# A change to a kernel

A Trainium2 kernel in raw Bass. Each change is traced through the code before it is run; then its result is given, and at the end why.

## The inputs

From the reference program:

~~~python
D_MODEL = 1024
BATCH = 1
SEQ = 1024
DEPTH = 1
CTX_LEN = 256
GRID_W = 64
NORM_EPS = 1e-6
ROPE_BASE = 10000.0
Q_BLOCK = 128
GDN_HEADS = 4
GDN_DK = 128
GDN_DV = 128
GDN_CHUNK = 64
CONV_W = 5
GDN_WIDTH = GDN_HEADS * GDN_DV
GDN_QK = GDN_HEADS * GDN_DK
GDN_CONV_CH = 2 * GDN_QK + GDN_WIDTH
GDN_COLS = GDN_CONV_CH + GDN_WIDTH + 4 * GDN_HEADS
MLA_HEADS = 4
MLA_Q_RANK = 256
MLA_KV_RANK = 128
MLA_NOPE = 64
MLA_ROPE = 32
MLA_V = 64
MLA_WIDTH = MLA_HEADS * MLA_V
MLA_COLS = MLA_Q_RANK + MLA_KV_RANK + MLA_ROPE + MLA_WIDTH
MLA_SCALE = (MLA_NOPE + MLA_ROPE) ** -0.5
DIFF_HEADS = 4
DIFF_QK = 32
DIFF_V = 64
DIFF_WIDTH = DIFF_HEADS * DIFF_V
DIFF_QK_COLS = DIFF_HEADS * 2 * DIFF_QK
DIFF_COLS = 2 * DIFF_QK_COLS + 2 * DIFF_WIDTH
DIFF_SCALE = DIFF_QK ** -0.5
MIX_WIDTH = GDN_WIDTH + MLA_WIDTH + DIFF_WIDTH
IN_COLS = GDN_COLS + MLA_COLS + DIFF_COLS
kernel_name = 'hybrid_parallel_groups_dit_block'
_drawn_inputs = setup_inputs
def setup_inputs(seed: int = 0) -> dict:
    key = jax.random.key(seed)
    ks = jax.random.split(key, 20)
    L = DEPTH
    def nrm(k, shape, s):
        return jax.random.normal(k, shape, jnp.float32) * s
    dt = jnp.exp(jax.random.uniform(ks[11], (L, 2, GDN_HEADS), jnp.float32,
                                    minval=math.log(1e-3), maxval=math.log(1e-1)))
    return {
        'x': nrm(ks[0], (BATCH, SEQ, D_MODEL), 1.0),
        'c': nrm(ks[1], (BATCH, D_MODEL), 1.0),
        'ctx': nrm(ks[2], (BATCH, CTX_LEN, D_MODEL), 1.0),
        'c_ctx': nrm(ks[3], (D_MODEL,), 1.0),
        'ada_w': nrm(ks[4], (L, D_MODEL, 3 * D_MODEL), 0.5 * D_MODEL ** -0.5),
        'ada_b': nrm(ks[5], (L, 3 * D_MODEL), 0.01),
        'pre_gain': 1.0 + nrm(ks[6], (L, D_MODEL), 0.02),
        'post_gain': 1.0 + nrm(ks[7], (L, D_MODEL), 0.02),
        'w_in': nrm(ks[8], (L, D_MODEL, IN_COLS), D_MODEL ** -0.5),
        'gdn_conv': nrm(ks[9], (L, CONV_W, GDN_CONV_CH), CONV_W ** -0.5),
        'gdn_a_log': jnp.log(jax.random.uniform(ks[10], (L, 2, GDN_HEADS), jnp.float32, minval=1.0, maxval=16.0)),
        'gdn_dt_bias': dt + jnp.log(-jnp.expm1(-dt)),
        'gdn_out_gain': 1.0 + nrm(ks[12], (L, GDN_DV), 0.02),
        'mla_q_gain': 1.0 + nrm(ks[13], (L, MLA_Q_RANK), 0.02),
        'mla_w_uq': nrm(ks[14], (L, MLA_Q_RANK, MLA_HEADS * (MLA_NOPE + MLA_ROPE)), MLA_Q_RANK ** -0.5),
        'mla_kv_gain': 1.0 + nrm(ks[15], (L, MLA_KV_RANK), 0.02),
        'mla_w_ukv': nrm(ks[16], (L, MLA_KV_RANK, MLA_HEADS * (MLA_NOPE + MLA_V)), MLA_KV_RANK ** -0.5),
        'diff_lambda': nrm(ks[17], (L, 4, DIFF_QK), 0.1),
        'diff_sub_gain': 1.0 + nrm(ks[18], (L, DIFF_V), 0.02),
        'w_out': nrm(ks[19], (L, MIX_WIDTH, D_MODEL), MIX_WIDTH ** -0.5),
    }
def setup_inputs(seed=0):
    import zlib
    import numpy as np
    out = dict(_drawn_inputs(seed))
    spreads = {}
    factors = {'ada_b': 4.635,
     'pre_gain': 6.936,
     'post_gain': 8.0,
     'gdn_out_gain': 8.0,
     'mla_q_gain': 8.0,
     'mla_w_uq': 3.785,
     'mla_kv_gain': 8.0,
     'diff_lambda': 8.0,
     'diff_sub_gain': 8.0}
    for name, (base, spread) in spreads.items():
        noise = np.random.default_rng([zlib.crc32(name.encode()), seed]).standard_normal(out[name].shape)
        drawn = base * np.exp(spread * noise) if base else spread * noise
        out[name] = __import__('jax').numpy.asarray(drawn.astype(out[name].dtype))
    for name, factor in factors.items():
        out[name] = (out[name] * factor).astype(out[name].dtype)
    return out
~~~

## The kernel

This version passes the check below. Parts that the changes do not touch are left out, as marked.

~~~python
import math
from contextlib import ExitStack
import numpy as np
import concourse.bass as bass
from concourse import mybir
F32 = mybir.dt.float32
ALU = mybir.AluOpType
ACT = mybir.ActivationFunctionType
AX = mybir.AxisListType
P = 128
D = 1024
KD = D // P
LAT, CTX = 1024, 256
TOK = LAT + CTX
NT = TOK // P
NLAT = LAT // P
SEG = 512
H = 4
DK = 128
QK_COLS = H * DK
CONV_W = 5
EPS = 1e-6
GRID_W = 64
ROPE_BASE = 10000.0
MLA_NOPE, MLA_ROPE, MLA_V = 64, 32, 64
MLA_QK = MLA_NOPE + MLA_ROPE
MLA_SCALE = MLA_QK ** -0.5
Q_RANK, KV_RANK = 256, 128
DIFF_QK, DIFF_V = 32, 64
DIFF_SCALE = DIFF_QK ** -0.5
LAM_INIT = 0.8 - 0.6 * math.exp(0.0)
NEG = -1e30
GDN_TILES = ["misc"] + ["k"] * H + ["q"] * H + ["v"] * H
REST_TILES = ["za"] * 4 + ["cq"] * 2 + ["ckv"] + ["zb"] * 2 + ["dq"] * 2 + ["dk"] * 2 + ["dv"] * 2 + ["dz"] * 2
TILES = GDN_TILES + REST_TILES
LAT_ONLY = {"q", "za", "cq", "zb", "dq", "dz"}
W_RING = 3
GATES_AT = 7
KR0 = 64
LEVELS = [1 << i for i in range(7)]
COLS = {}
# ... lines 42 to 46 left out
NCOLS = _at
CONSTS = ["ident", "triu", "tril", "ones", "swap", "neg_f", "neg_b"] + [f"sib{b}" for b in LEVELS] + \
    [f"alt{b}" for b in LEVELS[1:]]
def segments(n):
    return [(s, min(SEG, n - s)) for s in range(0, n, SEG)]
def hybrid_block(nc, x, ctx_in, cols_d, const_d, rope_d, ada_w, w_in, w_uq, w_ukv, w_out, out):
    es = ExitStack()
    with es:
        def sb(name, shape):
            return es.enter_context(nc.sbuf_tensor(name, shape, F32))
        def sem(name):
            return es.enter_context(nc.semaphore(name))
        def need(eng, s, n):
            if n > 0:
                eng.wait_ge(s, n)
        ps = es.enter_context(nc.psum_tensor("ps", [P, 8, SEG], F32))
        hT_spill = nc.dram_tensor("hT_spill", [P, KD * TOK], F32, kind="Internal").ap()
        kr_spill = nc.dram_tensor("kr_spill", [MLA_ROPE, TOK], F32, kind="Internal").ap()
        cols = sb("cols", [P, NCOLS])
        const = sb("const", [P, len(CONSTS), P])
        GP = sb("GP", [P, D])
        ARENA_KB = 184
        arena = sb("arena", [P, ARENA_KB * 256])
        def view(kb, *shape):
            n = int(np.prod(shape))
            lo = int(kb * 256)
            assert lo + n <= ARENA_KB * 256
            v = arena[:, lo:lo + n]
            if len(shape) == 2:
                v = v.rearrange("p (a b) -> p a b", b=shape[1])
            if len(shape) == 3:
                v = v.rearrange("p (a b c) -> p a b c", b=shape[1], c=shape[2])
            return v
        def col(name, i=0, n=1):
            return cols[:, COLS[name][0] + i:COLS[name][0] + i + n]
        def cst(name):
            return const[:, CONSTS.index(name), :]
        def heads(ap):
            return ap.unsqueeze(1).broadcast_to([P, H, P])
        def per_head(ap):
            return ap.unsqueeze(2).broadcast_to([P, H, P])
        ident, ones = cst("ident"), cst("ones")
        small = sb("small", [P, 16 + 16 + 48 + 16 + 8 + 2 * NT + 6])
        _o = [0]
        def take(n):
            _o[0] += n
            return small[:, _o[0] - n:_o[0]]
        cs = take(16)
# ... lines 95 to 97 left out
        gp_col = take(8)
        ssq = take(NT)
        rstd = take(NT)
        eps_col = take(1)
        one_col = take(1)
        eps_q = take(1)
        eps_k = take(1)
        og_half = take(1)
        hT = view(0, KD, TOK)
        ada = [view(40 + 32 * i, KD, D) for i in range(3)]
        xin = view(136, 4, D)
        junk = view(152, D)
        gp_diag = view(156, KD, P)
        mod_row = view(160, D)
        w_ring = view(172, W_RING, KD, P)
        kT = view(40, H, TOK)
        qT = view(60, H, LAT)
# ... lines 115 to 117 left out
        RAW_W, CV_W = LAT + CTX + 8, LAT + CTX + 4
        CTX_RAW, CTX_CV = LAT + 6, LAT + 4
        def words(off, n):
            return arena[:, W0 + off:W0 + off + n]
# ... lines 122 to 129 left out
        def gate(i):
            lo = 16 * NT + i * 8 * NT
            return gates[:, lo:lo + 8 * NT].rearrange("p (c n) -> p c n", n=8)
        xa, na, en, sp, g_, beta, gam, tot, dtk, EG, EKD, GL, bek = [gate(i) for i in range(13)]
        ea = sb("ea", [P, 8])
        Q_all = view(0, NT, H * P)
        QK = view(116, 2 * NLAT, H * P)
        INVERSES = [[0, 1, 2, 3], [4, 5, 6, 7], [8, 9]]
        def inv_buf(b):
            return {"gbc": view(b, 8, P), "M": view(b, H, P), "N": view(b + 2, H, P), "tmp": view(b, H, P),
                    "At": view(b + 4, H, P), "E": view(b + 6, 8, P), "P": view(b + 6, H, P), "X": view(b + 8, H, P)}
        iv = [inv_buf(b) for b in (20, 30, 148, 158)]
        def inv_index(g, lev, s):
            return 6 * sum(len(q) for q in INVERSES[:g]) + lev * len(INVERSES[g]) + s
        S = view(20, 2, H * P)
        Sg = view(24, 2, H * P)
        R = view(28, 2, H * P)
# ... lines 147 to 179 left out
        NSET = NLAT * 3 * H
# ... lines 181 to 193 left out
        x_buf = view(126, 2, D)
        y_junk = view(134, D)
        yst = sb("yst", [P, 2 * NLAT])
        names = """cols_in const_in rope_in uq_in x_in0 x_in1 x_in2 x_in3 ada_in0 ada_in1 ada_in2 w_in0 w_in1 w_in2
        setup c_exp c_one c_rec c_silu ada_mm row_read mod_turn mod_add mod_A gp_done ssq_done rs_done xn_done xT_mm hT_dve hT_act
        diag_done gp_mm GP_done in_mm evac_done conv_step exp_done silu_done sq_done aux_mm aux_read rn_done
        fin_done pad_done misc_out spill spill_kr gt_d gt_a
# ... lines 201 to 205 left out
        qz_done sc_mm mx_done p_exp l_inv w_done wt_mm wt_ev_a wt_ev_d pv_mm pv_ev d_sqd d_red d_ln d_exp d_norm ot_mm mix_b
        wo_in y_mm y_sq y_ln y_exp y_scaled x2_in0 x2_in1 y_out0 y_out1 y_added""".split()
        sm = {n: sem(n) for n in names}
        x_in = [sm[f"x_in{i}"] for i in range(4)]
        ada_in = [sm[f"ada_in{i}"] for i in range(3)]
        w_in_s = [sm[f"w_in{i}"] for i in range(W_RING)]
        x2_in = [sm["x2_in0"], sm["x2_in1"]]
        y_out = [sm["y_out0"], sm["y_out1"]]
        xv = x.rearrange("(t p) d -> t p d", p=P)
        cv_d = ctx_in.rearrange("(t p) d -> t p d", p=P)
        out_v = out.rearrange("(t p) d -> t p d", p=P)
        NG = len(GDN_TILES)
        GROUPS = [(0, 4), (4, 4), (8, 2)]
        def ntok(kind):
            return LAT if kind in LAT_ONLY else TOK
# ... lines 221 to 235 left out
        AUX = aux_jobs()
        def aux_at(i, what):
            return [(j, a) for j, a in enumerate(AUX) if a[4] == i and a[0] in what]
        def head_of(t):
            return (t - 1) % H
        def y_of(t):
            kind = GDN_TILES[t]
            return {"q": lambda: qT[:, head_of(t), :], "k": lambda: kT[:, head_of(t), :],
                    "v": lambda: yv[t % 2]}[kind]()
        QKI = [t for t in range(NG) if GDN_TILES[t] in "qk"]
# ... lines 246 to 256 left out
        ROPED = [j for j, k in enumerate(REST_TILES) if k in ("dq", "dk")]
        ZT = [j for j, k in enumerate(REST_TILES) if k[0] == "z" or k == "dz"]
        CT = [j for j, k in enumerate(REST_TILES) if j not in ZT]
        order = [[8, 9] + list(range(8)), [9, 8] + list(range(7, -1, -1))]
        LATSTEP = [[m for m in range(20) if order[m % 2][m // 2] < NLAT]][0]
        UNITS = [(qb, u) for qb in range(NLAT) for i in range(H) for u in (i, H + i)]
        def sets_of(n):
            qb, u = UNITS[n]
            st = 3 * (qb * H + u % H)
            return [st] if u < H else [st + 1, st + 2]
        KSEG = segments(TOK)
        block = es.enter_context(nc.Block())
        @block.sync
        def _(sp):
            sp.dma_start(cols[:, :], cols_d).then_inc(sm["cols_in"], 16)
            sp.dma_start(ada[0], ada_w[0]).then_inc(ada_in[0], 16)
            for t in range(4):
                sp.dma_start(xin[:, t, :], xv[t]).then_inc(x_in[t], 16)
            sp.dma_start(const[:, :, :], const_d).then_inc(sm["const_in"], 16)
            sp.dma_start(ada[1], ada_w[1]).then_inc(ada_in[1], 16)
            for t in range(4, NT):
                sp.wait_ge(sm["xT_mm"], 8 * (t // 4))
                src = xv[t] if t < NLAT else cv_d[t - NLAT]
                sp.dma_start(xin[:, t % 4, :], src).then_inc(x_in[t % 4], 16)
                if t == 4:
                    sp.dma_start(w_ring[:, 0, :, :], w_in[0]).then_inc(w_in_s[0], 16)
                    sp.dma_start(ada[2], ada_w[2]).then_inc(ada_in[2], 16)
            for i in range(1, W_RING):
                sp.dma_start(w_ring[:, i, :, :], w_in[i]).then_inc(w_in_s[i], 16)
            for i in range(W_RING, NG):
                sp.wait_ge(sm["in_mm"], i - W_RING + 1)
                sp.dma_start(w_ring[:, i % W_RING, :, :], w_in[i]).then_inc(w_in_s[i % W_RING], 16)
            sp.wait_ge(sm["hT_dve"], 12)
            sp.wait_ge(sm["hT_act"], 12)
            sp.dma_start(hT_spill, arena[:, 0:KD * TOK]).then_inc(sm["spill"], 16)
            sp.wait_ge(sm["evac_done"], 1)
            sp.dma_start(kr_spill, misc[KR0:KR0 + MLA_ROPE, :]).then_inc(sm["spill_kr"], 16)
            for i in range(NG, NG + W_RING):
                sp.wait_ge(sm["in_mm"], min(i - W_RING + 1, NG))
                sp.dma_start(w_ring[:, i % W_RING, :, :], w_in[i]).then_inc(w_in_s[i % W_RING], 16)
            sp.wait_ge(sm["spill"], 16)
            sp.wait_ge(sm["spill_kr"], 16)
            sp.wait_ge(sm["ostat_d"], 1)
            sp.wait_ge(sm["s_upd"], 20)
            sp.wait_ge(sm["o1_done"], 16)
            sp.wait_ge(sm["oa_done"], 16)
            sp.dma_start(arena[:, 0:KD * TOK], hT_spill).then_inc(sm["hT_back"], 16)
            sp.dma_start(rope, rope_d).then_inc(sm["rope_in"], 16)
            sp.dma_start(krT[KR0:KR0 + MLA_ROPE, :], kr_spill).then_inc(sm["kr_back"], 16)
            sp.dma_start(uq_sb, w_uq).then_inc(sm["uq_in"], 16)
            sp.dma_start(ukv_sb, w_ukv).then_inc(sm["uq_in"], 16)
            for i in range(NG + W_RING, len(TILES)):
                sp.wait_ge(sm["in2_mm"], i - W_RING + 1 - NG)
                sp.dma_start(w_ring[:, i % W_RING, :, :], w_in[i]).then_inc(w_in_s[i % W_RING], 16)
            sp.wait_ge(sm["mq_done"], H)
            sp.wait_ge(sm["kr_done"], 1)
            sp.wait_ge(sm["mv_mm"], 5)
            sp.wait_ge(sm["mk_mm"], H)
            for k in range(KD):
                sp.dma_start(wo_sb[k], w_out[k]).then_inc(sm["wo_in"], 16)
            for t in range(NLAT):
                if t == 0:
                    sp.wait_ge(sm["wt_mm"], 3 * len(UNITS))
                if t >= 2:
                    sp.wait_ge(sm["y_added"], t - 1)
                sp.dma_start(x_buf[:, t % 2, :], xv[t]).then_inc(x2_in[t % 2], 16)
                if t >= 1:
                    sp.wait_ge(sm["y_added"], t)
                    sp.dma_start(out_v[t - 1], y_buf[:, (t - 1) % 2, :]).then_inc(y_out[(t - 1) % 2], 16)
            sp.wait_ge(sm["y_added"], NLAT)
            sp.dma_start(out_v[NLAT - 1], y_buf[:, (NLAT - 1) % 2, :]).then_inc(y_out[(NLAT - 1) % 2], 16)
            sp.wait_ge(y_out[0], 16 * (NLAT // 2))
            sp.wait_ge(y_out[1], 16 * (NLAT // 2))
        def wait_aux(pe, j):
            strict = "gates" in (AUX[j][0], AUX[j - 1][0], AUX[j - 2][0])
            need(pe, sm["aux_read"], j if strict else j - 1)
        def turn_x(pe, gi):
            t0, n = GROUPS[gi]
            for k in range(KD):
                q = gi * KD + k
                if k == 0:
                    pe.wait_ge(sm["const_in"], 16)
                    pe.wait_ge(sm["xn_done"], t0 + n)
                if q >= 4:
                    pe.wait_ge(sm["hT_dve"] if q % 2 == 0 else sm["hT_act"], (q - 4) // 2 + 1)
                for t in range(n):
                    last = nc.tensor.transpose(ps[:, 4 + q % 4, t * P:(t + 1) * P],
                                               xin[:, (t0 + t) % 4, k * P:(k + 1) * P], ident)
                last.then_inc(sm["xT_mm"], 1)
        def project(pe, i, n, free_sem, free_n, done, parity=None):
            parity = i % 2 if parity is None else parity
            pe.wait_ge(w_in_s[i % W_RING], 16 * (i // W_RING + 1))
            if free_sem is not None:
                need(pe, free_sem, free_n)
            for s, w in segments(n):
                for k in range(KD):
                    last = nc.tensor.matmul(ps[:, 3 * parity + s // SEG, 0:w], w_ring[:, i % W_RING, k, :],
                                            hT[:, k, s:s + w], start=(k == 0), stop=(k == KD - 1))
            last.then_inc(done, 1)
        def swap_q(pe, h):
            pe.wait_ge(sm["mq_ev"], h + 1)
            if h == 0:
                pe.wait_ge(sm["kr_t"], 1)
            need(pe, sm["mq_t"], h)
            for s, w in segments(LAT):
                last = nc.tensor.matmul(ps[KR0:KR0 + 32, 6 + s // SEG, 0:w],
                                        cst("swap")[KR0:KR0 + 32, KR0:KR0 + 32],
                                        QTm[KR0:KR0 + 32, h, s:s + w], start=True, stop=True)
            last.then_inc(sm["mq_swap"], 1)
        @block.tensor
        def _(pe):
            mm, tr = nc.tensor.matmul, nc.tensor.transpose
            pe.wait_ge(sm["c_silu"], 1)
            def modulate(piece):
                pe.wait_ge(ada_in[piece], 16)
                if piece == 2:
                    pe.wait_ge(sm["row_read"], 2)
                for i in range(2):
                    for k in range(KD):
                        last = mm(ps[0:2, i, :], cs[:, 2 * k:2 * k + 2], ada[piece][:, k, i * SEG:(i + 1) * SEG],
                                  start=(k == 0), stop=(k == KD - 1))
                last.then_inc(sm["ada_mm"], 1)
            def turn_mod(piece):
                if piece == 0:
                    pe.wait_ge(sm["const_in"], 16)
                pe.wait_ge(sm["row_read"], piece + 1)
                need(pe, sm["mod_add"], piece)
                for j in range(KD):
                    last = tr(ps[:, 2, 2 * j:2 * j + 2], mod_row[0:2, j * P:(j + 1) * P], ident[0:2, 0:2])
                last.then_inc(sm["mod_turn"], 1)
            modulate(0)
            turn_mod(0)
            pe.wait_ge(sm["row_read"], 1)
            modulate(1)
            turn_mod(1)
            for gi in range(3):
                turn_x(pe, gi)
            modulate(2)
            turn_mod(2)
            pe.wait_ge(sm["diag_done"], 1)
            for i in range(2):
                last = mm(ps[:, i, :], ones, gp_diag[:, 4 * i:4 * i + 4, :], start=True, stop=True)
            last.then_inc(sm["gp_mm"], 1)
            for i in range(NG + 3):
                if i < NG:
                    if i == 0:
                        pe.wait_ge(sm["hT_dve"], 12)
                        pe.wait_ge(sm["hT_act"], 12)
                        pe.wait_ge(sm["GP_done"], 1)
                    project(pe, i, ntok(GDN_TILES[i]), sm["evac_done"], i - 1, sm["in_mm"])
                for j, (_, t, s, w, _) in aux_at(i, ("ones",)):
                    if s == 0:
                        pe.wait_ge(sm["sq_done"], QKI.index(t) + 1)
                    wait_aux(pe, j)
                    mm(ps[:, 6 + j % 2, 0:w], ones, sqb[t % 2][:, s:s + w], start=True,
                       stop=True).then_inc(sm["aux_mm"], 1)
                for j, (what, t, s, w, _) in aux_at(i, ("gates", "turn", "logits")):
                    wait_aux(pe, j)
# ... lines 415 to 526 left out
            NR = len(REST_TILES)
# ... lines 528 to 648 left out
            def pv(n, gi):
# ... lines 650 to 657 left out
                V = V_tok if u < H else dv_tok
# ... lines 659 to 664 left out
            def turn_out(qb, n):
                pe.wait_ge(sm["d_norm"], qb + 1)
                pe.wait_ge(sm["wt_ev_d"], n)
                for i in range(4):
                    last = tr(ps[:, 6, i * P:(i + 1) * P], o_tok[:, qb % 2, i * P:(i + 1) * P], ident)
                last.then_inc(sm["ot_mm"], 1)
            NU = len(UNITS)
# ... lines 672 to 683 left out
            for t in range(NLAT):
                if t == 0:
                    pe.wait_ge(sm["wo_in"], 16 * KD)
                    pe.wait_ge(sm["mix_b"], 2 * NLAT)
                    pe.wait_ge(sm["p_exp"], NSET)
# ... lines 689 to 696 left out
        def _(act):
            A = nc.scalar.activation
            act.wait_ge(sm["cols_in"], 16)
            A(cs_e, col("c", 0, 16), ACT.Exp, scale=-1.0).then_inc(sm["c_exp"], 1)
            act.wait_ge(sm["setup"], 1)
            def x_stat(t):
                act.wait_ge(x_in[t % 4], 16 * (t // 4 + 1))
                need(act, sm["ssq_done"], t)
                A(junk, xin[:, t % 4, :], ACT.Square, accum_out=ssq[:, t:t + 1]).then_inc(sm["ssq_done"], 1)
                act.wait_ge(sm["ssq_done"], t + 1)
                A(rstd[:, t:t + 1], ssq[:, t:t + 1], ACT.Ln, scale=1.0 / D, bias=eps_col).then_inc(sm["rs_done"], 1)
                act.wait_ge(sm["rs_done"], 2 * t + 1)
                A(rstd[:, t:t + 1], rstd[:, t:t + 1], ACT.Exp, scale=-0.5).then_inc(sm["rs_done"], 1)
            def rows_out(piece):
                act.wait_ge(sm["ada_mm"], piece + 1)
                need(act, sm["mod_turn"], piece)
                A(mod_row[0:2, :], ps[0:2, 0:2, :].rearrange("p a b -> p (a b)"), ACT.Copy
                  ).then_inc(sm["row_read"], 1)
            for gi, (t0, n) in enumerate(GROUPS):
                for t in range(t0, t0 + n):
                    x_stat(t)
                if gi == 0:
                    rows_out(0)
                    rows_out(1)
                for k in range(1, KD, 2):
                    q = gi * KD + k
                    act.wait_ge(sm["xT_mm"], q + 1)
                    act.wait_ge(sm["mod_A"], 2)
                    m = 0 if t0 < NLAT else 1
                    A(hT[:, k, t0 * P:(t0 + n) * P], ps[:, 4 + q % 4, 0:n * P], ACT.Identity,
                      scale=mA[:, 2 * k + m:2 * k + m + 1], bias=mod[:, 2 * k + m:2 * k + m + 1]
                      ).then_inc(sm["hT_act"], 1)
            rows_out(2)
            act.wait_ge(sm["gp_mm"], 1)
            A(GP[:, :], ps[:, 0:2, :], ACT.Copy).then_inc(sm["GP_done"], 1)
            def turned_out(i):
                for j, (what, t, s, w, _) in aux_at(i, ("turn", "logits")):
                    act.wait_ge(sm["aux_mm"], j + 1)
                    bank = 6 + j % 2
                    if what == "logits":
                        A(gates[:, 0:16 * NT], ps[:, bank, 0:16 * NT], ACT.Copy).then_inc(sm["aux_read"], 1)
                        continue
                    h = head_of(t)
                    dst = k_tok if GDN_TILES[t] == "k" else v_tok
                    A(dst[:, s // P:(s + w) // P, h * P:(h + 1) * P],
                      ps[:, bank, 0:w].rearrange("p (c n) -> p c n", n=P), ACT.Copy,
                      scale=0.5 if GDN_TILES[t] == "v" else 1.0).then_inc(sm["aux_read"], 1)
            def gates_a(part):
                if part == 0:
                    act.wait_ge(sm["gt_d"], 2)
                    A(en, na, ACT.Exp, scale=-1.0).then_inc(sm["gt_a"], 1)
                    act.wait_ge(sm["gt_a"], 1)
                    A(en, en, ACT.Ln, bias=one_col).then_inc(sm["gt_a"], 1)
# ... lines 750 to 756 left out
            for i in range(NG + 3):
# ... lines 758 to 761 left out
                if i < NG:
                    act.wait_ge(sm["in_mm"], i + 1)
                    b = 3 * (i % 2)
                    if i == 0:
                        A(misc[:, 0:LAT], ps[:, b:b + 2, :], ACT.Copy)
                        A(misc[:, LAT:TOK], ps[:, b + 2, 0:CTX], ACT.Copy).then_inc(sm["evac_done"], 1)
                    else:
                        if i < 3:
# ... lines 770 to 772 left out
                        if GDN_TILES[i] != "q":
                            op = A(raw[i % 2][:, CTX_RAW:CTX_RAW + CTX], ps[:, b + 2, 0:CTX], ACT.Copy)
                        op.then_inc(sm["evac_done"], 1)
                t = i - 1
                if 1 <= t < NG:
                    n = LAT if GDN_TILES[t] == "q" else CV_W
                    act.wait_ge(sm["conv_step"], 5 * t)
                    need(act, sm["silu_done"], t - 1)
                    A(ebuf[:, 0:n], cv[t % 2][:, 0:n], ACT.Tanh, scale=0.5).then_inc(sm["exp_done"], 1)
                jobs = aux_at(i, ("ones",))
                for j, (_, t, s, w, _) in jobs:
                    act.wait_ge(sm["aux_mm"], j + 1)
                    big = float(DK) if GDN_TILES[t] == "q" else 1.0
                    A(sqb[t % 2][:, s:s + w], ps[:, 6 + j % 2, 0:w], ACT.Ln, scale=big,
                      bias=eps_q if GDN_TILES[t] == "q" else eps_k).then_inc(sm["aux_read"], 1)
                if jobs:
                    j, (_, t, _, _, _) = jobs[-1]
                    n = ntok(GDN_TILES[t])
                    act.wait_ge(sm["aux_read"], j + 1)
                    A(sqb[t % 2][:, 0:n], sqb[t % 2][:, 0:n], ACT.Exp, scale=-0.5).then_inc(sm["rn_done"], 1)
                turned_out(i)
            for g, group in enumerate(INVERSES):
# ... lines 795 to 870 left out
            def exps(st):
                act.wait_ge(sm["mx_done"], st + 1)
                if st >= 4:
                    prev = [q for q in range(len(UNITS)) if st - 4 in sets_of(q)][0]
                    act.wait_ge(sm["wt_mm"], 3 * (prev + 1))
                if st < 4:
                    act.wait_ge(sm["n_done"], 3)
                b = 3 * (st % 2)
                A(prob[:, st % 4, :], ps[:, b:b + 3, :].rearrange("p a b -> p (a b)")[:, 0:TOK], ACT.Exp,
                  bias=nmax[:, st:st + 1], accum_out=lsum[:, st:st + 1]).then_inc(sm["p_exp"], 1)
            def turned(n, gi):
                s, w = KSEG[gi]
                act.wait_ge(sm["wt_mm"], 3 * n + gi + 1)
                if gi == 0:
                    need(act, sm["pv_mm"], n - 1)
                A(wT[:, n % 2, s:s + w], ps[:, 6, 0:w], ACT.Copy).then_inc(sm["wt_ev_a"], 1)
            def d_stat(qb):
                act.wait_ge(sm["d_red"], qb + 1)
                A(drs[:, 4 * qb:4 * qb + 4], dss[:, 4 * qb:4 * qb + 4], ACT.Ln, scale=1.0 / DIFF_V,
                  bias=eps_col).then_inc(sm["d_ln"], 1)
                act.wait_ge(sm["d_ln"], qb + 1)
                A(drs[:, 4 * qb:4 * qb + 4], drs[:, 4 * qb:4 * qb + 4], ACT.Exp, scale=-0.5).then_inc(sm["d_exp"], 1)
# ... lines 893 to 915 left out
        def _(dve):
            V = nc.vector
# ... lines 918 to 921 left out
            dve.wait_ge(sm["c_exp"], 1)
            V.tensor_scalar(cs_e, cs_e, 1.0, None, ALU.add).then_inc(sm["c_one"], 1)
            dve.wait_ge(sm["c_one"], 1)
            V.reciprocal(cs_e, cs_e).then_inc(sm["c_rec"], 1)
            dve.wait_ge(sm["c_rec"], 1)
            V.tensor_tensor(cs, cs_e, col("c", 0, 16), ALU.mult).then_inc(sm["c_silu"], 1)
            def xn(gi):
                t0, n = GROUPS[gi]
                for t in range(t0, t0 + n):
                    dve.wait_ge(sm["rs_done"], 2 * t + 2)
                    V.tensor_scalar(xin[:, t % 4, :], xin[:, t % 4, :], rstd[:, t:t + 1], None,
                                    ALU.mult).then_inc(sm["xn_done"], 1)
            def hT_even(gi):
                t0, n = GROUPS[gi]
                m = 0 if t0 < NLAT else 1
                for k in range(0, KD, 2):
                    q = gi * KD + k
                    dve.wait_ge(sm["xT_mm"], q + 1)
                    V.tensor_scalar(hT[:, k, t0 * P:(t0 + n) * P], ps[:, 4 + q % 4, 0:n * P],
                                    mA[:, 2 * k + m:2 * k + m + 1], mod[:, 2 * k + m:2 * k + m + 1],
                                    ALU.mult, ALU.add).then_inc(sm["hT_dve"], 1)
            xn(0)
            mod3 = mod.rearrange("p (j c) -> p j c", c=2)
            def add_bias(piece):
                dve.wait_ge(sm["mod_turn"], piece + 1)
                V.tensor_tensor(mod3[:, 8 * piece:8 * piece + 8, :],
                                ps[:, 2, 0:16].rearrange("p (j c) -> p j c", c=2),
                                col("ada_b", 8 * piece, 8).unsqueeze(2).broadcast_to([P, 8, 2]), ALU.add
                                ).then_inc(sm["mod_add"], 1)
                dve.wait_ge(sm["mod_add"], piece + 1)
            add_bias(0)
            add_bias(1)
            mA3 = mA.rearrange("p (j c) -> p j c", c=2)
            V.tensor_scalar(mA, mod[:, 16:32], 1.0, None, ALU.add).then_inc(sm["mod_A"], 1)
            dve.wait_ge(sm["mod_A"], 1)
            V.tensor_tensor(mA3, mA3, col("pre", 0, 8).unsqueeze(2).broadcast_to([P, 8, 2]),
# ... lines 958 to 961 left out
            hT_even(1)
            xn(2)
            hT_even(2)
            add_bias(2)
            V.tensor_tensor(gp_col, mod3[:, 16:24, 0], col("post", 0, 8), ALU.mult).then_inc(sm["gp_done"], 1)
            dve.wait_ge(sm["gp_done"], 1)
            V.tensor_tensor(gp_diag, ident.unsqueeze(1).broadcast_to([P, KD, P]),
                            gp_col.unsqueeze(2).broadcast_to([P, KD, P]), ALU.mult).then_inc(sm["diag_done"], 1)
            def gates_d0():
                logits_read = [j for j, a in enumerate(AUX) if a[0] == "logits"][0] + 1
                dve.wait_ge(sm["aux_read"], logits_read)
                V.tensor_tensor(xa, lg[:, :, 8:16], col("dt", 0, 8).unsqueeze(1).broadcast_to([P, NT, 8]),
                                ALU.add).then_inc(sm["gt_d"], 1)
                dve.wait_ge(sm["gt_d"], 1)
                V.scalar_tensor_tensor(out=na, in0=xa, scalar=-1.0, in1=xa, op0=ALU.mult,
                                       op1=ALU.max).then_inc(sm["gt_d"], 1)
                dve.wait_ge(sm["gt_a"], 4)
                V.scalar_tensor_tensor(out=sp, in0=xa, scalar=0.0, in1=en, op0=ALU.max,
                                       op1=ALU.add).then_inc(sm["gt_d"], 1)
                dve.wait_ge(sm["gt_d"], 3)
                V.scalar_tensor_tensor(out=g_, in0=sp, scalar=-1.0, in1=ea[:, :].unsqueeze(1).broadcast_to([P, NT, 8]),
                                       op0=ALU.mult, op1=ALU.mult).then_inc(sm["gt_d"], 1)
# ... lines 984 to 1027 left out
                        op = V.scalar_tensor_tensor(out=y[:, LAT:TOK], in0=ebuf[:, CTX_CV:CTX_CV + CTX], scalar=1.0,
                                                    in1=cv[t % 2][:, CTX_CV:CTX_CV + CTX], op0=ALU.add, op1=ALU.mult)
                    op.then_inc(sm["silu_done"], 1)
            for g, group in enumerate(INVERSES):
                for s, c in enumerate(group):
                    dve.wait_ge(sm["gb_mm"], c + 1)
                    for d in range(2):
# ... lines 1035 to 1064 left out
                            V.tensor_tensor(iv[s]["P"], iv[s]["P"],
                                            ps[:, 2 * s, :].rearrange("p (h n) -> p h n", n=P),
                                            ALU.subtract).then_inc(sm["upd"], 1)
# ... lines 1068 to 1070 left out
            def h3(ap):
                return ap.rearrange("p (h n) -> p h n", n=P)
# ... lines 1073 to 1116 left out
            def z_dest(j):
                kind = REST_TILES[j]
                i = j - first_of[kind]
                return {"za": lambda: zbuf[:, i % 2, :], "zb": lambda: mixT[:, 4 + i, :],
                        "dz": lambda: mixT[:, 6 + i, :]}[kind]()
# ... lines 1122 to 1183 left out
            def row_max(n):
                for st in sets_of(n):
                    dve.wait_ge(sm["sc_mm"], st + 1)
                    b = 3 * (st % 2)
                    V.tensor_reduce(nmax[:, st:st + 1], ps[:, b:b + 3, :].rearrange("p a b -> p (a b)")[:, 0:TOK],
                                    AX.X, ALU.max, negate=True).then_inc(sm["mx_done"], 1)
            linv = [0]
            def counted(op):
                linv[0] += 1
                op.then_inc(sm["l_inv"], 1)
                return linv[0]
# ... lines 1195 to 1210 left out
            def turned(n):
                s, w = KSEG[2]
                dve.wait_ge(sm["wt_mm"], 3 * n + 3)
                need(dve, sm["pv_mm"], n - 1)
                V.tensor_copy(wT[:, n % 2, s:s + w], ps[:, 6, 0:w]).then_inc(sm["wt_ev_d"], 1)
            def out_part(n):
                qb, u = UNITS[n]
                dve.wait_ge(sm["pv_mm"], n + 1)
                dve.wait_ge(sm["l_inv"], linv[0])
                V.tensor_scalar(o_tok[:, qb % 2, u * 64:u * 64 + 64], ps[:, 7, u * 64:u * 64 + 64],
                                rinv[:, n:n + 1], None, ALU.mult).then_inc(sm["pv_ev"], 1)
            def diff_out(qb):
                return o_tok[:, qb % 2, H * 64:].rearrange("p (h n) -> p h n", n=64)
            def square(qb):
                dve.wait_ge(sm["pv_ev"], 8 * (qb + 1))
                V.tensor_tensor(d_sq, diff_out(qb), diff_out(qb), ALU.mult).then_inc(sm["d_sqd"], 1)
                dve.wait_ge(sm["d_sqd"], qb + 1)
                V.tensor_reduce(dss[:, 4 * qb:4 * qb + 4], d_sq, AX.X, ALU.add).then_inc(sm["d_red"], 1)
            def normalise(qb):
                dve.wait_ge(sm["d_exp"], qb + 1)
                V.tensor_tensor(diff_out(qb), diff_out(qb),
                                drs[:, 4 * qb:4 * qb + 4].unsqueeze(2).broadcast_to([P, H, 64]),
                                ALU.mult).then_inc(sm["d_norm"], 1)
            def mix(qb):
                dve.wait_ge(sm["ot_mm"], qb + 1)
                mx = mixT[:, :, qb * P:(qb + 1) * P]
                pso = ps[:, 6, :].rearrange("p (i n) -> p i n", n=P)
                V.scalar_tensor_tensor(out=mx[:, 4:6, :], in0=pso[:, 0:2, :], scalar=0.5,
                                       in1=mx[:, 4:6, :], op0=ALU.mult, op1=ALU.mult).then_inc(sm["mix_b"], 1)
                V.scalar_tensor_tensor(out=mx[:, 6:8, :], in0=pso[:, 2:4, :], scalar=lamt[:, 4:5],
                                       in1=mx[:, 6:8, :], op0=ALU.mult, op1=ALU.mult).then_inc(sm["mix_b"], 1)
            NU = len(UNITS)
# ... lines 1243 to 1271 left out
        @block.gpsimd
        def _(pool):
            G = nc.gpsimd
            pool.wait_ge(sm["ada_mm"], 3)
            for r in raw:
                G.memset(r[:, 0:2], 0.0).then_inc(sm["pad_done"], 1)
                G.memset(r[:, LAT + 2:LAT + 6], 0.0).then_inc(sm["pad_done"], 1)
                G.memset(r[:, RAW_W - 2:RAW_W], 0.0).then_inc(sm["pad_done"], 1)
            for i in range(NG + 3):
                t = i - 1
                if 1 <= t < NG:
                    y = y_of(t)
                    if GDN_TILES[t] in "qk":
                        n = ntok(GDN_TILES[t])
                        pool.wait_ge(sm["silu_done"], t)
                        need(pool, sm["fin_done"], QKI.index(t) - 1)
                        G.tensor_tensor(sqb[t % 2][:, 0:n], y[:, 0:n], y[:, 0:n], ALU.mult).then_inc(sm["sq_done"], 1)
# ... lines 1289 to 1322 left out
            def h3(ap):
                return ap.rearrange("p (h n) -> p h n", n=P)
# ... lines 1325 to 1382 left out
def constants():
# ... lines 1384 to 1392 left out
    const = np.ascontiguousarray(np.stack([np.asarray(m[n], np.float32) for n in CONSTS], axis=1))
# ... lines 1394 to 1399 left out
    rope = np.stack([np.tile(np.concatenate([cos, cos]), (4, 1)), np.tile(np.concatenate([-sin, sin]), (4, 1))],
                    axis=1)
    return const, np.ascontiguousarray(rope, dtype=np.float32)
def column_order():
    gdn = 4 * QK_COLS + 16
    mla = Q_RANK + KV_RANK + MLA_ROPE + H * MLA_V
    a, b = gdn, gdn + mla
    misc = np.full(P, -1)
    misc[0:16] = np.arange(4 * QK_COLS, gdn)
    misc[KR0:KR0 + MLA_ROPE] = a + Q_RANK + KV_RANK + np.arange(MLA_ROPE)
    qkv = np.concatenate([QK_COLS + np.arange(QK_COLS), np.arange(QK_COLS), 2 * QK_COLS + np.arange(QK_COLS)])
    za = 3 * QK_COLS + np.arange(QK_COLS)
    return np.concatenate([misc, qkv, za, a + np.arange(Q_RANK + KV_RANK),
                           a + Q_RANK + KV_RANK + MLA_ROPE + np.arange(H * MLA_V), b + np.arange(1024)])
def kernel(x, c, ctx, c_ctx, ada_w, ada_b, pre_gain, post_gain, w_in, gdn_conv, gdn_a_log, gdn_dt_bias,
# ... lines 1415 to 1418 left out
    tiles = lambda v: f(v).reshape(-1, P).T
    spread = lambda v: np.broadcast_to(f(v).reshape(1, -1), (P, f(v).size))
    const, rope = constants()
    conv = f(gdn_conv)[0].T.reshape(3, H, P, CONV_W)[[1, 0, 2]].transpose(2, 0, 1, 3).reshape(P, -1)
    cols = np.concatenate([
        np.stack([tiles(c), tiles(c_ctx)], axis=2).reshape(P, -1), tiles(ada_b[0]), tiles(pre_gain[0]),
        tiles(post_gain[0]), conv, tiles(gdn_out_gain[0]), tiles(mla_q_gain[0]), tiles(mla_kv_gain[0]),
        np.tile(f(diff_sub_gain)[0], 2).reshape(P, 1), spread(gdn_a_log[0]), spread(gdn_dt_bias[0]),
# ... lines 1427 to 1439 left out
    for name, a in arrays.items():
        a = np.ascontiguousarray(a)
        feeds[f"in_{name}"] = a
        args.append(nc.dram_tensor(f"in_{name}", a.shape, mybir.dt.from_np(a.dtype), kind="ExternalInput").ap())
    out = nc.dram_tensor("out_0", (LAT, D), F32, kind="ExternalOutput").ap()
# ... lines 1445 to 1448 left out
~~~

## The check

Each version is built for the chip and then run in the instruction-level simulator with its race detector on. The run must end, and the outputs must be finite and agree with the reference within bounds. A version can fail by a data race, a semaphore race, a deadlock, NaN or inf, wrong values, a read of memory that it has not written, or a refusal by the build. The simulator fills memory that was never written with NaN and refuses most reads of bytes that still belong to an earlier tile.

## Change 1, to the kernel above

~~~diff
--- before.py
+++ after.py
@@ -104,11 +104,11 @@
         eps_k = take(1)
         og_half = take(1)
         hT = view(0, KD, TOK)
-        ada = [view(40 + 32 * i, KD, D) for i in range(3)]
-        xin = view(136, 4, D)
-        junk = view(152, D)
+        ada = [view(40, KD, D), view(72, KD, D), view(72, KD, D)]
+        xin = view(104, NT, D)
+        junk = view(144, D)
         gp_diag = view(156, KD, P)
-        mod_row = view(160, D)
+        mod_row = view(168, D)
         w_ring = view(172, W_RING, KD, P)
         kT = view(40, H, TOK)
         qT = view(60, H, LAT)
@@ -194,7 +194,7 @@
         x_buf = view(126, 2, D)
         y_junk = view(134, D)
         yst = sb("yst", [P, 2 * NLAT])
-        names = """cols_in const_in rope_in uq_in x_in0 x_in1 x_in2 x_in3 ada_in0 ada_in1 ada_in2 w_in0 w_in1 w_in2
+        names = """cols_in const_in rope_in uq_in x_in0 x_in1 x_in2 ada_in0 ada_in1 ada_in2 w_in0 w_in1 w_in2
         setup c_exp c_one c_rec c_silu ada_mm row_read mod_turn mod_add mod_A gp_done ssq_done rs_done xn_done xT_mm hT_dve hT_act
         diag_done gp_mm GP_done in_mm evac_done conv_step exp_done silu_done sq_done aux_mm aux_read rn_done
         fin_done pad_done misc_out spill spill_kr gt_d gt_a
@@ -206,7 +206,7 @@
         qz_done sc_mm mx_done p_exp l_inv w_done wt_mm wt_ev_a wt_ev_d pv_mm pv_ev d_sqd d_red d_ln d_exp d_norm ot_mm mix_b
         wo_in y_mm y_sq y_ln y_exp y_scaled x2_in0 x2_in1 y_out0 y_out1 y_added""".split()
         sm = {n: sem(n) for n in names}
-        x_in = [sm[f"x_in{i}"] for i in range(4)]
+        x_in = [sm[f"x_in{i}"] for i in range(3)]
         ada_in = [sm[f"ada_in{i}"] for i in range(3)]
         w_in_s = [sm[f"w_in{i}"] for i in range(W_RING)]
         x2_in = [sm["x2_in0"], sm["x2_in1"]]
@@ -269,20 +269,16 @@
         @block.sync
         def _(sp):
             sp.dma_start(cols[:, :], cols_d).then_inc(sm["cols_in"], 16)
+            sp.dma_start(const[:, :, :], const_d).then_inc(sm["const_in"], 16)
             sp.dma_start(ada[0], ada_w[0]).then_inc(ada_in[0], 16)
-            for t in range(4):
-                sp.dma_start(xin[:, t, :], xv[t]).then_inc(x_in[t], 16)
-            sp.dma_start(const[:, :, :], const_d).then_inc(sm["const_in"], 16)
             sp.dma_start(ada[1], ada_w[1]).then_inc(ada_in[1], 16)
-            for t in range(4, NT):
-                sp.wait_ge(sm["xT_mm"], 8 * (t // 4))
-                src = xv[t] if t < NLAT else cv_d[t - NLAT]
-                sp.dma_start(xin[:, t % 4, :], src).then_inc(x_in[t % 4], 16)
-                if t == 4:
-                    sp.dma_start(w_ring[:, 0, :, :], w_in[0]).then_inc(w_in_s[0], 16)
-                    sp.dma_start(ada[2], ada_w[2]).then_inc(ada_in[2], 16)
-            for i in range(1, W_RING):
+            for gi, (t0, n) in enumerate(GROUPS):
+                for t in range(t0, t0 + n):
+                    sp.dma_start(xin[:, t, :], xv[t] if t < NLAT else cv_d[t - NLAT]).then_inc(x_in[gi], 16)
+            for i in range(W_RING):
                 sp.dma_start(w_ring[:, i, :, :], w_in[i]).then_inc(w_in_s[i], 16)
+            sp.wait_ge(sm["ada_mm"], 2)
+            sp.dma_start(ada[2], ada_w[2]).then_inc(ada_in[2], 16)
             for i in range(W_RING, NG):
                 sp.wait_ge(sm["in_mm"], i - W_RING + 1)
                 sp.dma_start(w_ring[:, i % W_RING, :, :], w_in[i]).then_inc(w_in_s[i % W_RING], 16)
@@ -341,7 +337,7 @@
                     pe.wait_ge(sm["hT_dve"] if q % 2 == 0 else sm["hT_act"], (q - 4) // 2 + 1)
                 for t in range(n):
                     last = nc.tensor.transpose(ps[:, 4 + q % 4, t * P:(t + 1) * P],
-                                               xin[:, (t0 + t) % 4, k * P:(k + 1) * P], ident)
+                                               xin[:, t0 + t, k * P:(k + 1) * P], ident)
                 last.then_inc(sm["xT_mm"], 1)
         def project(pe, i, n, free_sem, free_n, done, parity=None):
             parity = i % 2 if parity is None else parity
@@ -369,41 +365,46 @@
             pe.wait_ge(sm["c_silu"], 1)
             def modulate(piece):
                 pe.wait_ge(ada_in[piece], 16)
-                if piece == 2:
-                    pe.wait_ge(sm["row_read"], 2)
-                for i in range(2):
-                    for k in range(KD):
-                        last = mm(ps[0:2, i, :], cs[:, 2 * k:2 * k + 2], ada[piece][:, k, i * SEG:(i + 1) * SEG],
-                                  start=(k == 0), stop=(k == KD - 1))
+                need(pe, sm["row_read"], piece)
+                b = 6 if piece == 2 else 0
+                for k in range(KD):
+                    for i in range(2):
+                        last = mm(ps[64 * i:64 * i + 2, b + i, :], cs[:, 2 * k:2 * k + 2],
+                                  ada[piece][:, k, i * SEG:(i + 1) * SEG], start=(k == 0), stop=(k == KD - 1))
                 last.then_inc(sm["ada_mm"], 1)
             def turn_mod(piece):
                 if piece == 0:
                     pe.wait_ge(sm["const_in"], 16)
                 pe.wait_ge(sm["row_read"], piece + 1)
                 need(pe, sm["mod_add"], piece)
+                b = 6 if piece == 2 else 2
                 for j in range(KD):
-                    last = tr(ps[:, 2, 2 * j:2 * j + 2], mod_row[0:2, j * P:(j + 1) * P], ident[0:2, 0:2])
+                    r = 64 * (j // 4)
+                    last = tr(ps[:, b, 2 * j:2 * j + 2], mod_row[r:r + 2, j * P:(j + 1) * P],
+                              ident[r:r + 2, r:r + 2])
                 last.then_inc(sm["mod_turn"], 1)
             modulate(0)
             turn_mod(0)
-            pe.wait_ge(sm["row_read"], 1)
             modulate(1)
             turn_mod(1)
             for gi in range(3):
                 turn_x(pe, gi)
-            modulate(2)
-            turn_mod(2)
-            pe.wait_ge(sm["diag_done"], 1)
-            for i in range(2):
-                last = mm(ps[:, i, :], ones, gp_diag[:, 4 * i:4 * i + 4, :], start=True, stop=True)
-            last.then_inc(sm["gp_mm"], 1)
             for i in range(NG + 3):
                 if i < NG:
                     if i == 0:
                         pe.wait_ge(sm["hT_dve"], 12)
                         pe.wait_ge(sm["hT_act"], 12)
-                        pe.wait_ge(sm["GP_done"], 1)
                     project(pe, i, ntok(GDN_TILES[i]), sm["evac_done"], i - 1, sm["in_mm"])
+                if i == 1:
+                    modulate(2)
+                if i == 2:
+                    turn_mod(2)
+                if i == 3:
+                    pe.wait_ge(sm["diag_done"], 1)
+                    for b in range(2):
+                        last = mm(ps[:, 6 + b, :], ones, gp_diag[:, 4 * b:4 * b + 4, :], start=True, stop=True)
+                    last.then_inc(sm["gp_mm"], 1)
+                    pe.wait_ge(sm["GP_done"], 1)
                 for j, (_, t, s, w, _) in aux_at(i, ("ones",)):
                     if s == 0:
                         pe.wait_ge(sm["sq_done"], QKI.index(t) + 1)
@@ -699,24 +700,27 @@
             act.wait_ge(sm["cols_in"], 16)
             A(cs_e, col("c", 0, 16), ACT.Exp, scale=-1.0).then_inc(sm["c_exp"], 1)
             act.wait_ge(sm["setup"], 1)
-            def x_stat(t):
-                act.wait_ge(x_in[t % 4], 16 * (t // 4 + 1))
-                need(act, sm["ssq_done"], t)
-                A(junk, xin[:, t % 4, :], ACT.Square, accum_out=ssq[:, t:t + 1]).then_inc(sm["ssq_done"], 1)
-                act.wait_ge(sm["ssq_done"], t + 1)
-                A(rstd[:, t:t + 1], ssq[:, t:t + 1], ACT.Ln, scale=1.0 / D, bias=eps_col).then_inc(sm["rs_done"], 1)
-                act.wait_ge(sm["rs_done"], 2 * t + 1)
-                A(rstd[:, t:t + 1], rstd[:, t:t + 1], ACT.Exp, scale=-0.5).then_inc(sm["rs_done"], 1)
+            def x_stat(gi):
+                t0, n = GROUPS[gi]
+                act.wait_ge(x_in[gi], 16 * n)
+                for t in range(t0, t0 + n):
+                    need(act, sm["ssq_done"], t)
+                    A(junk, xin[:, t, :], ACT.Square, accum_out=ssq[:, t:t + 1]).then_inc(sm["ssq_done"], 1)
+                act.wait_ge(sm["ssq_done"], t0 + n)
+                r = rstd[:, t0:t0 + n]
+                A(r, ssq[:, t0:t0 + n], ACT.Ln, scale=1.0 / D, bias=eps_col).then_inc(sm["rs_done"], 1)
+                act.wait_ge(sm["rs_done"], 2 * gi + 1)
+                A(r, r, ACT.Exp, scale=-0.5).then_inc(sm["rs_done"], 1)
             def rows_out(piece):
                 act.wait_ge(sm["ada_mm"], piece + 1)
                 need(act, sm["mod_turn"], piece)
-                A(mod_row[0:2, :], ps[0:2, 0:2, :].rearrange("p a b -> p (a b)"), ACT.Copy
-                  ).then_inc(sm["row_read"], 1)
+                b = 6 if piece == 2 else 0
+                A(mod_row[0:2, 0:SEG], ps[0:2, b, :], ACT.Copy)
+                A(mod_row[64:66, SEG:D], ps[64:66, b + 1, :], ACT.Copy).then_inc(sm["row_read"], 1)
+            rows_out(0)
             for gi, (t0, n) in enumerate(GROUPS):
-                for t in range(t0, t0 + n):
-                    x_stat(t)
+                x_stat(gi)
                 if gi == 0:
-                    rows_out(0)
                     rows_out(1)
                 for k in range(1, KD, 2):
                     q = gi * KD + k
@@ -726,9 +730,6 @@
                     A(hT[:, k, t0 * P:(t0 + n) * P], ps[:, 4 + q % 4, 0:n * P], ACT.Identity,
                       scale=mA[:, 2 * k + m:2 * k + m + 1], bias=mod[:, 2 * k + m:2 * k + m + 1]
                       ).then_inc(sm["hT_act"], 1)
-            rows_out(2)
-            act.wait_ge(sm["gp_mm"], 1)
-            A(GP[:, :], ps[:, 0:2, :], ACT.Copy).then_inc(sm["GP_done"], 1)
             def turned_out(i):
                 for j, (what, t, s, w, _) in aux_at(i, ("turn", "logits")):
                     act.wait_ge(sm["aux_mm"], j + 1)
@@ -773,6 +774,11 @@
                         if GDN_TILES[i] != "q":
                             op = A(raw[i % 2][:, CTX_RAW:CTX_RAW + CTX], ps[:, b + 2, 0:CTX], ACT.Copy)
                         op.then_inc(sm["evac_done"], 1)
+                if i == 1:
+                    rows_out(2)
+                if i == 3:
+                    act.wait_ge(sm["gp_mm"], 1)
+                    A(GP[:, :], ps[:, 6:8, :], ACT.Copy).then_inc(sm["GP_done"], 1)
                 t = i - 1
                 if 1 <= t < NG:
                     n = LAT if GDN_TILES[t] == "q" else CV_W
@@ -928,8 +934,8 @@
             def xn(gi):
                 t0, n = GROUPS[gi]
                 for t in range(t0, t0 + n):
-                    dve.wait_ge(sm["rs_done"], 2 * t + 2)
-                    V.tensor_scalar(xin[:, t % 4, :], xin[:, t % 4, :], rstd[:, t:t + 1], None,
+                    dve.wait_ge(sm["rs_done"], 2 * gi + 2)
+                    V.tensor_scalar(xin[:, t, :], xin[:, t, :], rstd[:, t:t + 1], None,
                                     ALU.mult).then_inc(sm["xn_done"], 1)
             def hT_even(gi):
                 t0, n = GROUPS[gi]
@@ -940,16 +946,16 @@
                     V.tensor_scalar(hT[:, k, t0 * P:(t0 + n) * P], ps[:, 4 + q % 4, 0:n * P],
                                     mA[:, 2 * k + m:2 * k + m + 1], mod[:, 2 * k + m:2 * k + m + 1],
                                     ALU.mult, ALU.add).then_inc(sm["hT_dve"], 1)
-            xn(0)
             mod3 = mod.rearrange("p (j c) -> p j c", c=2)
             def add_bias(piece):
                 dve.wait_ge(sm["mod_turn"], piece + 1)
                 V.tensor_tensor(mod3[:, 8 * piece:8 * piece + 8, :],
-                                ps[:, 2, 0:16].rearrange("p (j c) -> p j c", c=2),
+                                ps[:, 6 if piece == 2 else 2, 0:16].rearrange("p (j c) -> p j c", c=2),
                                 col("ada_b", 8 * piece, 8).unsqueeze(2).broadcast_to([P, 8, 2]), ALU.add
                                 ).then_inc(sm["mod_add"], 1)
                 dve.wait_ge(sm["mod_add"], piece + 1)
             add_bias(0)
+            xn(0)
             add_bias(1)
             mA3 = mA.rearrange("p (j c) -> p j c", c=2)
             V.tensor_scalar(mA, mod[:, 16:32], 1.0, None, ALU.add).then_inc(sm["mod_A"], 1)
@@ -962,11 +968,12 @@
             hT_even(1)
             xn(2)
             hT_even(2)
-            add_bias(2)
-            V.tensor_tensor(gp_col, mod3[:, 16:24, 0], col("post", 0, 8), ALU.mult).then_inc(sm["gp_done"], 1)
-            dve.wait_ge(sm["gp_done"], 1)
-            V.tensor_tensor(gp_diag, ident.unsqueeze(1).broadcast_to([P, KD, P]),
-                            gp_col.unsqueeze(2).broadcast_to([P, KD, P]), ALU.mult).then_inc(sm["diag_done"], 1)
+            def gate_row():
+                add_bias(2)
+                V.tensor_tensor(gp_col, mod3[:, 16:24, 0], col("post", 0, 8), ALU.mult).then_inc(sm["gp_done"], 1)
+                dve.wait_ge(sm["gp_done"], 1)
+                V.tensor_tensor(gp_diag, ident.unsqueeze(1).broadcast_to([P, KD, P]),
+                                gp_col.unsqueeze(2).broadcast_to([P, KD, P]), ALU.mult).then_inc(sm["diag_done"], 1)
             def gates_d0():
                 logits_read = [j for j, a in enumerate(AUX) if a[0] == "logits"][0] + 1
                 dve.wait_ge(sm["aux_read"], logits_read)
@@ -1028,6 +1035,8 @@
                         op = V.scalar_tensor_tensor(out=y[:, LAT:TOK], in0=ebuf[:, CTX_CV:CTX_CV + CTX], scalar=1.0,
                                                     in1=cv[t % 2][:, CTX_CV:CTX_CV + CTX], op0=ALU.add, op1=ALU.mult)
                     op.then_inc(sm["silu_done"], 1)
+                if i == 2:
+                    gate_row()
             for g, group in enumerate(INVERSES):
                 for s, c in enumerate(group):
                     dve.wait_ge(sm["gb_mm"], c + 1)
@@ -1272,7 +1281,7 @@
         @block.gpsimd
         def _(pool):
             G = nc.gpsimd
-            pool.wait_ge(sm["ada_mm"], 3)
+            pool.wait_ge(sm["xT_mm"], 24)
             for r in raw:
                 G.memset(r[:, 0:2], 0.0).then_inc(sm["pad_done"], 1)
                 G.memset(r[:, LAT + 2:LAT + 6], 0.0).then_inc(sm["pad_done"], 1)
~~~

### Trace

1. The hunks, in order.
   - Views: `ada` becomes 40–72, 72–104 and 72–104 KiB. `xin` becomes ten tiles at 104–144, `junk` 144–148, `mod_row` 168–172. `gp_diag` stays at 156–160.
   - `x_in3` is dropped, leaving one semaphore per group.
   - Sync queue: const right after cols, x loads unguarded, ring slots 0–2 unguarded, `ada[2]` after `ada_mm` 2.
   - `turn_x` indexes `xin[:, t0 + t]`.
   - PE: the halves of `modulate` go to partitions 0 and 64. Piece 2 uses banks 6 and 7 and runs at i=1, `turn_mod(2)` at i=2, the gate broadcast at i=3.
   - ACT: `x_stat` per group, `rows_out` in two copies, `rows_out(2)` at i=1, the GP copy at i=3.
   - DVE: `xn` waits per group and sits after `add_bias(0)`; `gate_row` ends i=2.
   - Pool: the pad memsets wait for `xT_mm` 24.

2. Space. `xin` is 10·4 KiB, so 104+40=144, where `junk` starts. `mod_row` ends at 172, where `w_ring` starts, and the ring's 12 KiB end exactly at 184. Of these early buffers only `ada[1]` and `ada[2]` overlap, and the arena does not grow.

3. Can `ada[2]` overwrite `ada[1]` while it is read? `sp.wait_ge(sm["ada_mm"], 2)` precedes the load. The second increment sits on the last matmul of `modulate(1)`, and the Trainium skill's TensorE page says MATMULs start and complete in program order. All reads of `ada[1]` are over.

4. x loads. Group totals are 64, 64 and 32, and `act.wait_ge(x_in[gi], 16 * n)` waits for each full total, so no partial count can satisfy it. Each tile has its own bytes, so the removed `xT_mm` wait guards no slot reuse. Ring slots 0–2 are also first uses. Loads for i=3 to 15 keep `in_mm >= i-2`.

5. Statistics. Group 0 raises `ssq_done` to 4, then `rs_done` to 1 and 2. Group 1 waits for 3 and ends at 4; group 2 ends at 6. DVE waits for 2, 4 and 6. `need(act, sm["ssq_done"], t)` still orders the `junk` writes. Ln reads `ssq` only after t0+n, and Exp waits for 2·gi+1. The in-place multiply follows the Square reads.

6. Start-up cycle? PE modulates piece 0; ACT runs `rows_out(0)` (`row_read` 1); PE turns it (`mod_turn` 1); DVE adds (`mod_add` 1) and enters `xn(0)`. ACT is then in `x_stat(0)`, which needs only DMA. PE's `modulate(1)` needs `row_read` 1, and ACT's `rows_out(1)` needs `ada_mm` 2 and `mod_turn` 1. PE's `turn_mod(1)` needs `row_read` 2 and `mod_add` 1. DVE's `add_bias(1)` follows. Every wait has an earlier producer.

7. `modulate` interleaves two accumulation groups. Does the second start flag clear the first group's bits? For i=0 the output is bank b, partitions 0–1; for i=1 it is bank b+1, partitions 64–65. The clear covers one bank and the quadrants written, so neither touches the other. Partition 64 is a legal column-tile start, and M=2 with K=128 fits.

8. `rows_out` writes row 0:2 columns 0–511 and row 64:66 columns 512–1023. `turn_mod` reads r=0 for j=0..3 (columns up to 511) and r=64 for j=4..7 (columns 512 up). Each read is of written bytes, and `ident[64:66,64:66]` is a 2×2 identity. Only the second copy increments. ScalarE is strict FIFO, but FIFO start alone is not a completion claim. Both copies are on one in-order datapath, and the increment is on the later, equal-sized one. The `misc` pair at i=0 has the same shape, though that does not itself settle silicon timing.

9. Do `turn_mod`'s row tiles collide? j=3 contracts at partition 0 and j=4 at partition 64, both writing all 128 partitions of bank 2 (bank 6 for piece 2), with no wait between. The Trainium skill's PSUM page says different row tiles may not access one bank at the same time, and that this raises an error or gives silently wrong sums on silicon. These writes go to different columns (2j) and are in TensorE program order. A checker that follows memory accesses sees disjoint bytes on one in-order engine. The chip hazard stays real; whether the simulator models it is not visible here.

10. Banks 0–2 before `project(0)`. PE itself saw `row_read` 2. Bank 2's last reader is `add_bias(1)`, which precedes `mod_A` and thus `hT_dve` 12, awaited at i=0. Removing the `GP_done` wait there is harmless, since banks 0 and 1 no longer hold the gate broadcast.

11. Banks 6 and 7 at i=1. Their last users are q=22 (DVE) and q=23 (ACT), covered by `hT_dve` and `hT_act` 12. `modulate(2)` raises `ada_mm` to 3. ACT at i=1 evacuates after `in_mm` 2, already issued, then copies; `row_read` is 3. At i=2 `turn_mod(2)` waits for 3 before bank 6; `add_bias(2)` reads bank 6 after `mod_turn` 3. At i=3 the broadcast waits for `diag_done`, which follows `mod_add` 3. ACT copies banks 6:8, and PE waits for `GP_done` before aux work.

12. Would an aux job at i=1 or 2 use bank 6 or 7 unguarded? Placement is in `aux_jobs`, left out. A ones job needs `sq_done`, and the first square (t=1) is issued in Pool's i=2 trip, so i=3 suits the loop's NG+3 trips. The position of the logits job is not shown, so no fault can be stated.

13. Cycle inside the loop? PE i=2 projects after `evac_done` 1, then waits for `row_read` 3 from ACT's i=1. DVE's i=2 trip needs tiles 1 and 2, which PE projects before either new wait. PE i=3 issues `project(3)` before waiting for `diag_done`, so ACT's evacuation of tile 3 can finish and reach `gp_mm`. No edge returns from ACT's i=3 to DVE's `gate_row` on the printed lines.

14. Later overlays. `ada[2]` at 72–104 meets `qT` head 3 (72–76), written for tile 8, long after `ada_mm` 3. `kT` at 40–60 meets only `ada[0]`. `QK` at 116–148 comes after the loop. Pool's memsets wait for `xT_mm` 24, the last read of `xin` (3·8 turns); they no longer wait for `ada_mm` 3, so `raw` must lie clear of 72–104. The offset `W0` and the views built on it are unprinted. `mod_row`'s move from 160 to 168 fits work buffers reaching past 160, while `gp_diag` at 156–160 must be idle through i=3.

15. Weighing. All printed counts meet their waits, no cycle appears, and every early overlay has an ordering edge. The riskiest new access is the gate path's use of banks 6 and 7 inside the projection loop, closed by `pe.wait_ge(sm["GP_done"], 1)` at i=3 and `row_read` 3 before `turn_mod(2)`. What remains is the row-tile hazard of step 9 and the unprinted placements of steps 12 and 14; a failure there would show as a race. The forecast is a pass.

Verdict before the run: it passes the check (chance of passing: 77 in 100).

### Result

The version failed with a data race.

~~~text
PsumBankConflict: PSUM bank conflict (core 0): PE WRITE(ps) and the earlier PE WRITE(ps) both use PSUM bank 2, partitions 0-31, and nothing orders them: the earlier instruction is PE instruction #20 and engine PE is only synchronized with PE instructions through #16. PSUM collision: two Tensor Engine matmuls from different row tiles (stationary operands at SBUF partitions 0 and 64, tiling mode 32x128) write the same PSUM bank quadrant (partitions 0-127 and 0-127) without ordering. The PE array runs different row tiles of one tiling mode concurrently; on trn2 this is NRT error 1004 (PSUM_COLLISION) at 4 or more fp32 columns per matmul and silently wrong sums at 1-2 columns.
Prior Instruction I-211 :  PE Matmult out=[dt.float32@ps_set+1030:[[4096, 128], [1, 2]]] in=[dt.float32@const_set:[[2560, 2], [1, 2]], dt.float32@arena_set+43392:[[47104, 2], [1, 128]]] start_tensor_calc=True stop_tensor_calc=True is_transpose=True tile_size=(32, 128) tile_position=(0, 0) 
Current Instruction I-212 :  PE Matmult out=[dt.float32@ps_set+1032:[[4096, 128], [1, 2]]] in=[dt.float32@const_set+163904:[[2560, 2], [1, 2]], dt.float32@arena_set+3058176:[[47104, 2], [1, 128]]] start_tensor_calc=True stop_tensor_calc=True is_transpose=True tile_size=(32, 128) tile_position=(64, 0) 
~~~

## Trying a fix

Step 9 names this hazard. PE instruction #20 (I-211) is the j=3 transpose at row 0, I-212 the j=4 one at row 64, both into bank 2. A completion wait must separate them; one inside `turn_mod` also covers bank 6 for piece 2.

~~~diff
--- before.py
+++ after.py
@@ -381,4 +381,7 @@
                 for j in range(KD):
                     r = 64 * (j // 4)
+                    if j == 4:
+                        last.then_inc(sm["mod_turn"], 1)
+                        pe.wait_ge(sm["mod_turn"], 2 * piece + 1)
                     last = tr(ps[:, b, 2 * j:2 * j + 2], mod_row[r:r + 2, j * P:(j + 1) * P],
                               ident[r:r + 2, r:r + 2])
@@ -714,5 +717,5 @@
             def rows_out(piece):
                 act.wait_ge(sm["ada_mm"], piece + 1)
-                need(act, sm["mod_turn"], piece)
+                need(act, sm["mod_turn"], 2 * piece)
                 b = 6 if piece == 2 else 0
                 A(mod_row[0:2, 0:SEG], ps[0:2, b, :], ACT.Copy)
@@ -949,5 +952,5 @@
             mod3 = mod.rearrange("p (j c) -> p j c", c=2)
             def add_bias(piece):
-                dve.wait_ge(sm["mod_turn"], piece + 1)
+                dve.wait_ge(sm["mod_turn"], 2 * piece + 2)
                 V.tensor_tensor(mod3[:, 8 * piece:8 * piece + 8, :],
                                 ps[:, 6 if piece == 2 else 2, 0:16].rearrange("p (j c) -> p j c", c=2),
~~~

The j=3 transpose signals completion before j=4 starts, so the row tiles never overlap. `mod_turn` now rises twice per piece: PE waits for 1, 3, 5, ACT for 2 and 4, DVE for 2, 4, 6. The next piece still waits for `row_read` and `mod_add`, so no extra increment races a wait, and PE's wait depends only on its own earlier work. Left-out aux placements and work views could still hide a second fault, but a pass is likelier. Chance of passing: 82 in 100.

The patched version passed the check.

The run confirms that a semaphore wait between the two row tiles removes the reported fault and that the new `mod_turn` counts fit. The patch cures it, though the patched version was not run on a chip. It gives up any overlap of j=4 with j=3 in each piece. A wait was not the only cure, although the attempt says that one "must separate them": j=4..7 could write a second bank, with `add_bias` reading both.

## Why change 1 failed

The deciding rule is on the Trainium skill's PSUM page: different row tiles may not write one bank × quadrant at the same time. Disjoint columns and program order do not lift it. Before the change every j read `mod_row[0:2, ...]` with `ident[0:2, 0:2]`, a single row tile, which protected bank 2. On a chip, writes of 2 columns fall in the class of silently wrong sums.

The trace in hindsight. Step 9 found the pair and the right rule, then set both aside: "A checker that follows memory accesses sees disjoint bytes on one in-order engine." That is no description of this check, which compares row tile and bank × quadrant. The step did add that the simulator's modelling was not visible, but step 15 forecast a pass with the hazard named as remaining. It also called the gate path's use of banks 6 and 7 the riskiest new access, when the reported pair was in bank 2.

The printed lines were enough: r jumps from 0 to 64, the bank does not change, and nothing waited inside the j loop. A missing order that is certain from the code should have outranked doubt about what is modelled.

Step 7 asked the bank question for `modulate`, whose halves go to banks b and b+1. `turn_mod` had neither that separation nor a wait. The doubts in steps 12 and 14 were no finding, and the patched version, which keeps those placements, passes.

To carry over. When a change moves some TensorE operands of a loop to another start partition, list row tile and PSUM bank for each trip. Two different row tiles of one tiling mode writing one bank × quadrant, with neither a wait for the first one's completion nor an explicit drain between them, is a fault, even at disjoint columns and in program order.
